# A change to a kernel

A Trainium2 kernel in raw Bass. Each change is traced through the code before it is run; then its result is given, and at the end why.

## The inputs

From the reference program:

~~~python
D_MODEL = 1024
BATCH = 1
SEQ = 1024
DEPTH = 1
N_META = 16
D_MIX = D_MODEL
LRU_WIDTH = D_MIX // 2
LRU_HEADS = 8
LRU_HEAD_DIM = LRU_WIDTH // LRU_HEADS
LRU_CONV = 4
LRU_C = 8.0
MLA_HEADS = 8
QK_NOPE = 64
QK_ROPE = 32
QK_DIM = QK_NOPE + QK_ROPE
V_DIM = (D_MIX - LRU_WIDTH) // MLA_HEADS
Q_LORA = 256
KV_LORA = 128
ROPE_THETA = 10000.0
Q_BLOCK = 128
D_FF = 2816
FFN_CONV = 3
EPS = 1e-6
NEG_INF = -1e30
IN_COLS = 2 * LRU_WIDTH + Q_LORA + KV_LORA + QK_ROPE
kernel_name = "hymba_rglru_mla_convglu_encoder"
_drawn_inputs = setup_inputs
def setup_inputs(seed: int = 0) -> dict:
    key = jax.random.key(seed)
    ks = jax.random.split(key, 32)
    f32 = jnp.float32
    def nrm(k, shape, fan_in):
        return jax.random.normal(k, shape, f32) * (fan_in ** -0.5)
    def gain(k, shape):
        return 1.0 + 0.02 * jax.random.normal(k, shape, f32)
    L = DEPTH
    a0 = jax.random.uniform(ks[10], (L, 2, LRU_WIDTH), f32, 0.9, 0.999)
    return {
        "x": jax.random.normal(ks[0], (BATCH, SEQ, D_MODEL), f32),
        "meta_tokens": jax.random.normal(ks[1], (N_META, D_MODEL), f32),
        "norm_mix_g": gain(ks[2], (L, D_MODEL)),
        "w_in": nrm(ks[3], (L, D_MODEL, IN_COLS), D_MODEL),
        "conv_lru_w": nrm(ks[4], (L, LRU_CONV, LRU_WIDTH), LRU_CONV),
        "conv_lru_b": 0.01 * jax.random.normal(ks[5], (L, LRU_WIDTH), f32),
        "lru_w_a": nrm(ks[6], (L, 2, LRU_HEADS, LRU_HEAD_DIM, LRU_HEAD_DIM), LRU_HEAD_DIM),
        "lru_b_a": 0.1 * jax.random.normal(ks[7], (L, 2, LRU_WIDTH), f32),
        "lru_w_x": nrm(ks[8], (L, 2, LRU_HEADS, LRU_HEAD_DIM, LRU_HEAD_DIM), LRU_HEAD_DIM),
        "lru_b_x": 0.1 * jax.random.normal(ks[9], (L, 2, LRU_WIDTH), f32),
        "lru_lambda": jnp.log(a0) - jnp.log1p(-a0),
        "lru_gate_g": gain(ks[11], (L, LRU_WIDTH)),
        "q_latent_g": gain(ks[12], (L, Q_LORA)),
        "w_uq": nrm(ks[13], (L, Q_LORA, MLA_HEADS * QK_DIM), Q_LORA),
        "kv_latent_g": gain(ks[14], (L, KV_LORA)),
        "w_ukv": nrm(ks[15], (L, KV_LORA, MLA_HEADS * (QK_NOPE + V_DIM)), KV_LORA),
        "q_norm_g": gain(ks[16], (L, QK_DIM)),
        "k_norm_g": gain(ks[17], (L, QK_DIM)),
        "mla_out_g": gain(ks[18], (L, MLA_HEADS * V_DIM)),
        "w_out": nrm(ks[19], (L, D_MIX, D_MODEL), D_MIX),
        "norm_ffn_g": gain(ks[20], (L, D_MODEL)),
        "w_ffn_up": nrm(ks[21], (L, D_MODEL, 2 * D_FF), D_MODEL),
        "conv_ffn_w": nrm(ks[22], (L, FFN_CONV, D_FF), FFN_CONV),
        "conv_ffn_b": 0.01 * jax.random.normal(ks[23], (L, D_FF), f32),
        "w_ffn_down": nrm(ks[24], (L, D_FF, D_MODEL), D_FF),
    }
def setup_inputs(seed=0):
    import zlib
    import numpy as np
    out = dict(_drawn_inputs(seed))
    spreads = {}
    factors = {'lru_b_a': 4.846,
     'lru_b_x': 3.138,
     'lru_gate_g': 5.191,
     'q_latent_g': 5.53,
     'kv_latent_g': 3.043,
     'q_norm_g': 5.045,
     'k_norm_g': 5.48,
     'mla_out_g': 5.512,
     'norm_ffn_g': 5.176,
     'conv_ffn_b': 8.0}
    for name, (base, spread) in spreads.items():
        noise = np.random.default_rng([zlib.crc32(name.encode()), seed]).standard_normal(out[name].shape)
        drawn = base * np.exp(spread * noise) if base else spread * noise
        out[name] = __import__('jax').numpy.asarray(drawn.astype(out[name].dtype))
    for name, factor in factors.items():
        out[name] = (out[name] * factor).astype(out[name].dtype)
    return out
~~~

## The kernel

This version passes the check below. Parts that the changes do not touch are left out, as marked.

~~~python
from contextlib import ExitStack
import numpy as np
import concourse.bass as bass
from concourse import mybir
F32 = mybir.dt.float32
F32R = mybir.dt.float32r
ACT = mybir.ActivationFunctionType
ALU = mybir.AluOpType
AX = mybir.AxisListType
P = 128
D = 1024
KD = D // P
META = 16
SEQ = 1024
T = META + SEQ
XT = SEQ // P
NT = XT + 1
# ... lines 18 to 21 left out
HEADS = 8
NOPE, ROPE = 64, 32
QK = NOPE + ROPE
VD = 64
# ... lines 26 to 53 left out
def f32(ap):
    return ap.bitcast(F32)
# ... lines 56 to 62 left out
def split_products(nc, out, w_h, w_l, x_h, x_l, first, last):
    nc.tensor.matmul(out, w_h, x_h, start=first, stop=False)
    nc.tensor.matmul(out, w_h, x_l, start=False, stop=False)
    return nc.tensor.matmul(out, w_l, x_h, start=False, stop=last)
# ... lines 67 to 102 left out
def front_phase(nc, place, con, yl, qk, v, bank, dram, sem):
    par, ident, ones, stat = con["par"], con["ident"], con["ones"], con["stat"]
# ... lines 105 to 143 left out
    v_q, r_kv, v_pe = lt[:, 0:NT], lt[:, 16:16 + NT], lt[:, 32:32 + NT]
# ... lines 145 to 188 left out
    def rows(i):
        return token_rows(i)[0]
# ... lines 191 to 201 left out
    def kv_heads(i):
        return kv_ps(i).rearrange("p (h d) -> p h d", d=NOPE + VD)
    def by_bank(ap):
        return ap.rearrange("p (b h) d -> p b h d", b=2)
    with nc.Block() as block:
# ... lines 207 to 261 left out
        def _(pool):
            nc.gpsimd.memset(con["ones"], 1.0).then_inc(sem["ones"], 1)
# ... lines 264 to 266 left out
            cs = con["rope_c"].unsqueeze(2).broadcast_to((P, NT, 2, ROPE))
# ... lines 268 to 270 left out
            nc.gpsimd.tensor_tensor(cg, cs, g, ALU.mult).then_inc(sem["tables"], 1)
# ... lines 272 to 278 left out
            for n, ts in PARTS:
                x, c, s = kpe[0:n, ts], cg[0:n, ts, 1], sg[0:n, ts, 1]
                nc.gpsimd.tensor_tensor(kr[0:n, ts], x, c, ALU.mult).then_inc(sem["kpe_rope"], 1)
# ... lines 282 to 286 left out
            for n, ts in PARTS:
                nc.gpsimd.tensor_tensor(kr[0:n, ts], kr[0:n, ts], kx[0:n, ts], ALU.add).then_inc(sem["kpe_rope"], 1)
# ... lines 289 to 292 left out
            for i in range(NT):
                n, b = rows(i), i % 2
                pool.wait_ge(sem["roped"], 3 * i + 3)
                nc.gpsimd.tensor_tensor(ra[b][0:n], ra[b][0:n], rp[b][0:n], ALU.add).then_inc(sem["rope_sum"], 1)
                pool.wait_ge(sem["head_rstd"], i + 1)
                rq, rk = (stat[0:n, b, 32 + 8 * w:40 + 8 * w].unsqueeze(2).broadcast_to((n, HEADS, ROPE)) for w in range(2))
# ... lines 299 to 303 left out
        def _(act):
            link = chain(act, sem["act_link"])
            def high_w(n):
                cols = ROPE if tiles[n][0] == "k" else P
                act.wait_ge(sem["w_in"][n % 3], 16 * (n // 3 + 1))
                nc.scalar.activation(w_h[n % 3][:, :, 0:cols], w_raw[n % 3][:, :, 0:cols], ACT.Copy).then_inc(sem["w_hi"], 1)
            def high_gw(f):
                act.wait_ge(sem["gw_in"], 16 * (f + 1))
                nc.scalar.activation(gw_h, gw_raw, ACT.Copy).then_inc(sem["gw_hi"], 1)
# ... lines 313 to 323 left out
            def high_x(j):
                n, t0 = LOADS[j]
                act.wait_ge(sem["x_t"], j + 1)
                nc.scalar.activation(xn_h[:, :, t0:t0 + n], tp(j)[:, :, 0:n], ACT.Copy).then_inc(sem["x_hi"], 1)
# ... lines 328 to 336 left out
            def read_c(k, c):
# ... lines 338 to 342 left out
                nc.scalar.activation(c_h[:, k, c0:c0 + cn], x, ACT.Copy, scale=g).then_inc(sem["c_hi"], 1)
            def high_xc(f):
# ... lines 345 to 348 left out
                nc.scalar.activation(xc_h, xc[f % 2], ACT.Copy).then_inc(sem["xc_hi"], 1)
            def gates(f):
                for d in range(2):
                    if f:
                        act.wait_ge(sem["scanned"], 2 * (f - 1) + d + 1)
                    for w, out in ((0, A[d]), (1, X[d])):
                        hb = con["hb"][:, 4 * f + 2 * d + w:4 * f + 2 * d + w + 1]
                        for c, (c0, cn) in enumerate(CH):
                            wait_unit(act, ("G", f, d, w, c))
                            nc.scalar.activation(out[:, c0:c0 + cn], ps(("G", f, d, w, c))[:, 0:cn], ACT.Tanh,
                                                 bias=hb, scale=0.5).then_inc(sem["read_act"], 1)
            def decay(f, between):
# ... lines 361 to 364 left out
                for d in range(2):
                    nc.scalar.activation(W[d], A[d], ACT.Tanh, bias=p2[d], scale=p2[d]).then_inc(sem["w_tanh"], 1)
# ... lines 367 to 370 left out
                for d in range(2):
                    nc.scalar.activation(A[d], A[d], ACT.Exp, bias=n4[d], scale=n4[d]).then_inc(sem["a_exp"], 1)
# ... lines 373 to 382 left out
            nc.scalar.activation(con["lam_t"][:, 1, :], con["lam_t"][:, 0, :], ACT.Exp, scale=-1.0).then_inc(sem["lam_e"], 1)
# ... lines 384 to 442 left out
            for n, ts in PARTS:
                nc.scalar.activation(psq[0:n, ts], st_ps[0:n, ts, 16:16 + ROPE], ACT.Square).then_inc(sem["pe_sq"], 1)
            for n, ts in PARTS:
                nc.scalar.activation(kpe[0:n, ts], st_ps[0:n, ts, 16:16 + ROPE], ACT.Copy).then_inc(sem["kpe_tm"], 1)
            act.wait_ge(sem["uq_in"], 16)
            nc.scalar.activation(uq_h, uq_raw, ACT.Copy).then_inc(sem["uq_hi"], 1)
            act.wait_ge(sem["ukv_in"], 16)
            nc.scalar.activation(ukv_h, ukv_raw, ACT.Copy).then_inc(sem["ukv_hi"], 1)
# ... lines 451 to 453 left out
            for n, ts in PARTS:
                nc.scalar.activation(r_kv[0:n, ts], r_kv[0:n, ts], ACT.Sqrt).then_inc(sem["kv_std"], 1)
            def head_std(i):
                st = stat[0:rows(i), i % 2]
                act.wait_ge(sem["head_var"], 2 * i + 2)
                nc.scalar.activation(st[:, 16:32], st[:, 16:32], ACT.Sqrt).then_inc(sem["head_std"], 1)
            for i in range(NT):
                n = rows(i)
                act.wait_ge(sem["q_mm"], i + 1)
                if i:
# ... lines 464 to 471 stand in the diff
                else:
                    act.wait_ge(sem["k_summed"], i)
                nc.scalar.activation(ksq[0:n], kv_heads(i)[0:n, :, 0:NOPE], ACT.Square, scale=r_kv[0:n, i:i + 1])\
                  .then_inc(sem["k_squares"], 1)
# ... lines 476 to 482 stand in the diff
            def low_w(n):
                cols = ROPE if tiles[n][0] == "k" else P
                dve.wait_ge(sem["w_hi"], n + 1)
                nc.vector.tensor_tensor(w_l[n % 3][:, :, 0:cols], w_raw[n % 3][:, :, 0:cols], f32(w_h[n % 3][:, :, 0:cols]),
                                        ALU.subtract).then_inc(sem["w_lo"], 1)
            def low_gw(f):
                dve.wait_ge(sem["gw_hi"], f + 1)
                nc.vector.tensor_tensor(gw_l, gw_raw, f32(gw_h), ALU.subtract).then_inc(sem["gw_lo"], 1)
            def var_x(j):
                n, _ = LOADS[j]
                dve.wait_ge(sem["x_sq"], j + 1)
                nc.vector.tensor_scalar(x_ss[0:n, j:j + 1], x_ss[0:n, j:j + 1], 1.0 / D, EPS, ALU.mult, ALU.add)\
# ... lines 495 to 550 left out
            def low_xc(f):
                dve.wait_ge(sem["xc_hi"], f + 1)
                nc.vector.tensor_tensor(xc_l, xc[f % 2], f32(xc_h), ALU.subtract).then_inc(sem["xc_lo"], 1)
# ... lines 554 to 558 left out
            def recurrence(f):
# ... lines 560 to 571 left out
                nc.vector.tensor_tensor(yl[:, f, :], yl[:, f, :], W[1], ALU.add).then_inc(sem["lru_sum"], 1)
# ... lines 573 to 642 left out
            nc.vector.tensor_tensor(uq_l, uq_raw, f32(uq_h), ALU.subtract).then_inc(sem["uq_lo"], 1)
            gate_out(1)
            dve.wait_ge(sem["ukv_hi"], 1)
            nc.vector.tensor_tensor(ukv_l, ukv_raw, f32(ukv_h), ALU.subtract).then_inc(sem["ukv_lo"], 1)
# ... lines 647 to 649 left out
            for n, ts in PARTS:
                nc.vector.reciprocal(r_kv[0:n, ts], r_kv[0:n, ts]).then_inc(sem["kv_rstd"], 1)
            dve.wait_ge(sem["tables"], 3)
            dve.wait_ge(sem["read_dve"], len(dve_reads))
            def rope_parts(i):
                n, b = rows(i), i % 2
                dve.wait_ge(sem["q_squares"], i + 1)
                if i >= 2:
                    dve.wait_ge(sem["rope_done"], i - 1)
                x = q_heads(i)[0:n, :, :, NOPE:QK]
                c, s = (w[0:n, i, 0].unsqueeze(1).unsqueeze(1).broadcast_to((n, 2, HEADS // 2, ROPE)) for w in (cg, sg))
                p = by_bank(rp[b][0:n])
                nc.vector.tensor_tensor(by_bank(ra[b][0:n]), x, c, ALU.mult).then_inc(sem["roped"], 1)
                nc.vector.tensor_tensor(p[:, :, :, 0:half], x[:, :, :, half:], s[:, :, :, 0:half], ALU.mult)\
                  .then_inc(sem["roped"], 1)
                nc.vector.tensor_tensor(p[:, :, :, half:], x[:, :, :, 0:half], s[:, :, :, half:], ALU.mult)\
                  .then_inc(sem["roped"], 1)
            def sum_q(i):
                st = stat[0:rows(i), i % 2]
                dve.wait_ge(sem["q_squares"], i + 1)
                nc.vector.tensor_reduce(st[:, 16:24], qsq[0:rows(i)], AX.X, ALU.add).then_inc(sem["q_summed"], 1)
            def sum_k(i):
                st = stat[0:rows(i), i % 2]
                dve.wait_ge(sem["k_squares"], i + 1)
                nc.vector.tensor_reduce(st[:, 24:32], ksq[0:rows(i)], AX.X, ALU.add).then_inc(sem["k_summed"], 1)
            def head_var(i):
                n = rows(i)
                st = stat[0:n, i % 2]
                dve.wait_ge(sem["q_summed"], i + 1)
                nc.vector.tensor_scalar(st[:, 16:24], st[:, 16:24], 1.0 / QK, v_q[0:n, i:i + 1], ALU.mult, ALU.add)\
                  .then_inc(sem["head_var"], 1)
# ... lines 681 to 686 stand in the diff
                dve.wait_ge(sem["head_std"], i + 1)
                if i >= 2:
                    dve.wait_ge(sem["rope_done"], i - 1)
                nc.vector.reciprocal(st[:, 32:48], st[:, 16:32]).then_inc(sem["head_rstd"], 1)
                dve.wait_ge(sem["head_rstd"], i + 1)
# ... lines 692 to 716 stand in the diff
                n = at_unit[u]
                before = last_user(bank_no[n], n)
                if before:
                    wait_read(pe, before)
# ... lines 721 to 754 left out
            def statistics():
                pe.wait_ge(sem["ones"], 1)
# ... lines 757 to 789 left out
            for i in range(NT):
# ... lines 791 to 803 left out
                else:
                    pe.wait_ge(sem["kv_read"], i - 1)
# ... lines 806 to 816 left out
def attention_phase(nc, place, con, qk, v, ym, h_res, wo_raw, bank, dram, sem):
# ... lines 818 to 870 left out
    def before(j):
# ... lines 872 to 889 left out
    def rows(g):
        return P if g % SLOTS < XT else META
    G = HEADS * SLOTS
    def recip_row(eng, h):
        eng.wait_ge(sem["o_read"], h + 1)
        eng.dma_start(rs, o_sb[VD:VD + 1].rearrange("p (a b) -> p a b", b=XT)).then_inc(sem["sums_in"], 16)
# ... lines 896 to 900 left out
        eng.dma_start(rb, dram["recip"].unsqueeze(0).broadcast_to([VD, SEQ])).then_inc(sem["recip_in"], 16)
    with nc.Block() as block:
        @block.sync
        def _(sp):
# ... lines 905 to 917 left out
            for k in range(KD):
                sp.dma_start(wo_raw[k], dram["w_out"][P * k:P * k + P, 0:D // 2]).then_inc(sem["wo_first"], 16)
# ... lines 920 to 922 left out
        def _(pool):
# ... lines 924 to 932 left out
            vt = v[0:META, XT, :].rearrange("p (h d) -> p h d", h=HEADS)
# ... lines 934 to 937 left out
        def _(act):
            def job(j):
# ... lines 940 to 944 left out
                if kind[:2] in ("tq", "tk"):
                    c = int(kind[2])
                    out = (q_h if kind[1] == "q" else k_h)[b]
                    ins = nc.scalar.activation(out[0:QK, 512 * c:512 * c + 512], side[0:QK], ACT.Copy,
                                               scale=gain[kind[1]])
# ... lines 950 to 1009 left out
        def _(dve):
            link = chain(dve, sem["dve_link3"])
            n_hi = [0]
            def job(j):
# ... lines 1014 to 1021 left out
                if kind[:2] in ("tq", "tk"):
                    cs = slice(512 * int(kind[2]), 512 * int(kind[2]) + 512)
# ... lines 1024 to 1051 left out
            for h, s in steps:
# ... lines 1053 to 1056 left out
                def low_half(c):
# ... lines 1058 to 1062 left out
                    cs = slice(512 * c, 512 * c + 512)
# ... lines 1064 to 1082 left out
                if h >= 1 and s == (7 if h < HEADS else 2):
                    dve.wait_ge(sem["recip_in"], 16 * h)
                    nc.vector.tensor_tensor(y_of(h - 1), rb, o_sb[0:VD], ALU.mult).then_inc(sem["y_mul"], 1)
# ... lines 1086 to 1096 left out
        def _(pe):
# ... lines 1098 to 1159 left out
            def scores(g, c):
# ... lines 1161 to 1163 left out
                cs = slice(512 * c, 512 * c + 512)
# ... lines 1165 to 1175 left out
            def pv(g, c):
# ... lines 1177 to 1183 left out
                cs = slice(512 * c, 512 * c + 512)
# ... lines 1185 to 1208 left out
PAIRS = XT // 2
NB = 7
PC = NB * (KD // 2) * P
# ... lines 1212 to 1214 left out
M_XL = M_YM + (KD // 2) * (SEQ + 2) - 2 * PC
M_R2 = M_XL + PAIRS * PC
# ... lines 1217 to 1225 left out
def out_phase(nc, place, con, yl, ym, h, raw0, x_h, x_l, up_raw, s_h, s_l, halo, bank, dram, sem):
# ... lines 1227 to 1248 left out
    par, ident, ones = con["par"], con["ident"], con["ones"]
# ... lines 1250 to 1252 left out
    def rows(i):
        return P if i < XT else 2
# ... lines 1255 to 1258 left out
    def ym_cols(i):
        return slice(P * i, P * i + P) if i < XT else slice(SEQ, SEQ + 2)
# ... lines 1261 to 1264 left out
        if units[u][1] == XT:
            return ymeta_h, ymeta_l
        return y_h[(u - 1) % 2], y_l[(u - 1) % 2]
# ... lines 1268 to 1273 stand in the diff
        return h[:, i, :] if i < XT else hm
    def hn_of(t):
        return hn[t % 2]
# ... lines 1277 to 1279 left out
        return {"b11": a[:, 0:half], "b21": a[:, half:], "b22": b[:, half:], "t1": tb[0], "t3": b[:, 0:half],
                "t2": tb[1], "t4": tb[2]}[name]
    def piece(x, n):
# ... lines 1283 to 1289 stand in the diff
            return []
        if t > NT - 1:
            return list(range(NBLK - 5, NBLK))
# ... lines 1293 to 1296 left out
    with nc.Block() as block:
# ... lines 1298 to 1308 left out
        def _(pool):
            for u in range(LAST):
                c, i = units[u]
                n = rows(i)
                yh, y_lo = y_of(u)
                pool.wait_ge(sem["y_hi"], 2 * u + 1)
                nc.gpsimd.tensor_tensor(y_lo[:, 0:LF, 0:n], yl[:, :, yl_cols(i)], f32(yh[:, 0:LF, 0:n]),
                                        ALU.subtract).then_inc(sem["y_lo"], 1)
                pool.wait_ge(sem["y_hi"], 2 * u + 2)
                nc.gpsimd.tensor_tensor(y_lo[:, LF:, 0:n], ym[:, :, ym_cols(i)], f32(yh[:, LF:, 0:n]),
                                        ALU.subtract).then_inc(sem["y_lo"], 1)
        @block.scalar
        def _(act):
            def split_y(u):
# ... lines 1323 to 1326 left out
                yh = y_of(u)[0]
                nc.scalar.activation(yh[:, 0:LF, 0:n], yl[:, :, yl_cols(i)], ACT.Copy).then_inc(sem["y_hi"], 1)
                nc.scalar.activation(yh[:, LF:, 0:n], ym[:, :, ym_cols(i)], ACT.Copy).then_inc(sem["y_hi"], 1)
            def split_w(m):
# ... lines 1331 to 1336 left out
                nc.scalar.activation(wo_h[m // KD][:, k, :], raw_of(m), ACT.Copy, scale=g).then_inc(sem["wo_hi"], 1)
# ... lines 1338 to 1342 left out
            for k in range(KD):
# ... lines 1344 to 1351 left out
                else:
                    nc.scalar.activation(ysq[k % 2][:, 0:2], ym[:, k - LF, SEQ:], ACT.Square).then_inc(sem["ysq"], 1)
                    nc.scalar.activation(ysq[k % 2][:, 2:], ym[:, k - LF, 0:SEQ], ACT.Square).then_inc(sem["ysq"], 1)
# ... lines 1355 to 1358 left out
            def square_h(t):
                i = units[NT + t][1]
                n = rows(i)
                act.wait_ge(sem["h_done"], 2 * (NT + t) + 2)
# ... lines 1363 to 1366 left out
                nc.scalar.activation(hn_of(t)[0:n], res(i)[0:n], ACT.Square, accum_out=ss2[0:n, t:t + 1]).then_inc(sem["h_sq"], 1)
# ... lines 1368 to 1371 left out
            def high_h(n):
# ... lines 1373 to 1375 left out
                if n == 2 * NB:
                    act.wait_ge(sem["y_lo"], Y_ALL)
                nc.scalar.activation(piece(x_h, n), block_ps(n), ACT.Copy).then_inc(sem["hn_hi"], 1)
# ... lines 1379 to 1401 left out
            nc.scalar.activation(halo, bank(0)[:, 0:2 * KD].rearrange("p (k n) -> p k n", n=2)[:, :, 1], ACT.Copy)\
              .then_inc(sem["halo_in"], 1)
        @block.vector
        def _(dve):
# ... lines 1406 to 1417 left out
            for k in range(KD):
# ... lines 1419 to 1422 left out
                else:
                    dve.wait_ge(sem["ysum"], k)
                    nc.vector.tensor_tensor(ysum[w], ysum[w], ysq[k % 2], ALU.add).then_inc(sem["ysum"], 1)
            dve.wait_ge(sem["yss_mm"], 1)
            ss = side[:, 0:4 * NT].rearrange("p (i t) -> p i t", t=2)[:, :, 0]
            nc.vector.tensor_scalar(r_y[:, 0:2 * XT], ss[:, 0:2 * XT], 1.0 / LRU, EPS, ALU.mult, ALU.add)\
              .then_inc(sem["y_var"], 1)
            nc.vector.tensor_scalar(r_y[0:2, 2 * XT:], ss[0:2, 2 * XT:], 1.0 / LRU, EPS, ALU.mult, ALU.add)\
# ... lines 1431 to 1435 left out
            def add_groups(u):
                c, i = units[u]
                n = rows(i)
                cs = slice(half * c, half * c + half)
# ... lines 1440 to 1446 stand in the diff
            def var_h(t):
                n = rows(units[NT + t][1])
                dve.wait_ge(sem["h_sq"], t + 1)
                nc.vector.tensor_scalar(ss2[0:n, t:t + 1], ss2[0:n, t:t + 1], 1.0 / D, EPS, ALU.mult, ALU.add)\
                  .then_inc(sem["h_var"], 1)
            def normalise(t):
                i = units[NT + t][1]
                n = rows(i)
                dve.wait_ge(sem["h_std"], t + 1)
                link(nc.vector.reciprocal(r2[0:n, t:t + 1], ss2[0:n, t:t + 1]))
                nc.vector.scalar_tensor_tensor(out=hn_of(t)[0:n], in0=res(i)[0:n], scalar=r2[0:n, t:t + 1], in1=fg[0:n],
                                               op0=ALU.mult, op1=ALU.mult).then_inc(sem["hn"], 1)
            def token_sums(p):
# ... lines 1460 to 1463 left out
                nc.vector.tensor_tensor(tb[0], b[:, 0:half], a[:, 0:half], ALU.subtract).then_inc(sem["tok_sum"], 1)
                dve.wait_ge(sem["tok_sum"], 4 * p + 1)
                nc.vector.tensor_tensor(b[:, 0:half], b[:, half:], b[:, 0:half], ALU.subtract).then_inc(sem["tok_sum"], 1)
                nc.vector.tensor_tensor(tb[1], b[:, half:], tb[0], ALU.subtract).then_inc(sem["tok_sum"], 1)
                dve.wait_ge(sem["tok_sum"], 4 * p + 3)
                nc.vector.tensor_tensor(tb[2], a[:, half:], tb[1], ALU.subtract).then_inc(sem["tok_sum"], 1)
            def low_h(n):
                dve.wait_ge(sem["hn_hi"], n + 1)
                if n == 2 * NB:
                    dve.wait_ge(sem["y_lo"], Y_ALL)
                if n == 3 * NB:
                    dve.wait_ge(sem["wo_mm"], 2 * NT)
                nc.vector.tensor_tensor(piece(x_l, n), block_ps(n), f32(piece(x_h, n)), ALU.subtract)\
                  .then_inc(sem["hn_lo"], 1)
# ... lines 1478 to 1481 left out
            for t in range(NT):
# ... lines 1483 to 1494 left out
                if t == 1:
                    dve.wait_ge(sem["up_hi"], 1)
                    nc.vector.tensor_tensor(s_l[0], up_raw[:, 0].rearrange("p (k n) -> p k n", k=4), f32(s_h[0]),
                                            ALU.subtract).then_inc(sem["up_lo"], 1)
        @block.tensor
        def _(pe):
            def transpose_block(n):
                p, b = divmod(n, NB)
                if BLOCKS[b][0] == "b":
# ... lines 1504 to 1511 stand in the diff
                ins.then_inc(sem["hn_t"], 1)
            for u, (c, i) in enumerate(units):
# ... lines 1514 to 1521 stand in the diff
                    pe.wait_ge(sem["y_var"], 2)
                for k in range(KD):
# ... lines 1524 to 1530 stand in the diff
                    if k % 2 and k // 2 < len(blocks):
                        transpose_block(blocks[k // 2])
                if u == 2:
                    pe.wait_ge(sem["ysum"], KD)
                    for j in range(NT):
                        m = rows(j)
                        for w in range(2):
                            o = side[0:m, 2 * (2 * j + w):2 * (2 * j + w) + 2]
                            ins = nc.tensor.matmul(o, ysum[w][:, cols(j)], ones[:, 0:2], start=True, stop=True)
# ... lines 1540 to 1543 left out
            pe.wait_ge(sem["h_done"], 4 * NT)
# ... lines 1545 to 1547 left out
def ffn_phase(nc, place, con, h, x_h, x_l, up_raw, s_h, s_l, halo, bank, dram, out, sem):
# ... lines 1549 to 1557 left out
    dn_h, dn_l, dn_raw, a_h, a_l = [], [], [], [], []
    for e in range(2):
        dn_h.append(place(f"dn_h{e}", at, (D,), F32R)); at += D
        dn_l.append(place(f"dn_l{e}", at, (D,), F32R))
        dn_raw.append(place(f"dn_raw{e}", at, (D,))); at += D
        a_h.append(place(f"a_h{e}", at, (SEQ,), F32R)); at += SEQ
        a_l.append(place(f"a_l{e}", at, (SEQ,), F32R)); at += SEQ
# ... lines 1565 to 1570 stand in the diff
    GROUPS = NFF // 2
    NU = 2 * XT
    raw = [up_raw[:, b].rearrange("p (k n) -> p k n", k=4) for b in range(4)]
# ... lines 1574 to 1585 left out
    def acc(j, a):
        b = PRODUCTS[j][2]
        return bank(a if b == 0 else b)
# ... lines 1589 to 1594 stand in the diff
        return 14 * g + 7 * a + n
    def sums(g, a, n):
        return 8 * g + 4 * a + n
# ... lines 1598 to 1601 left out
    def reads(g, n):
        return NU * g + n + 1
    def ready(eng, name, value):
        if not isinstance(value, int) or value > 0:
            eng.wait_ge(sem[name], value)
# ... lines 1607 to 1611 left out
    with nc.Block() as block:
        @block.sync
        def _(sp):
# ... lines 1615 to 1639 left out
            for n in range(NU):
                i, c = TILES[n // 2], n % 2
                sp.wait_ge(sem["dn_read"], reads(GROUPS - 1, n + 1))
# ... lines 1643 to 1646 left out
        def _(pool):
            def low_down(g):
                for e in range(2):
                    pool.wait_ge(sem["dn_hi"], 2 * g + e + 1)
                    nc.gpsimd.tensor_tensor(dn_l[e], dn_raw[e], f32(dn_h[e]), ALU.subtract).then_inc(sem["dn_lo"], 1)
# ... lines 1652 to 1654 left out
        def _(act):
            def col(name, i):
                return par[:, bass.ds(COLS[name] + i, 1)]
            def high(slot, x):
                nc.scalar.activation(s_h[slot], x, ACT.Copy).then_inc(sem["up_hi"], 1)
# ... lines 1660 to 1672 left out
            def high_s2(g, a):
                ready(act, "pr_mm", products(g, a, 0))
                ready(act, "up_sum", sums(g, a, SUM_S2))
                high(2, raw[A11])
            def high_s3(g, a):
                ready(act, "pr_mm", products(g, a, P1))
                ready(act, "up_sum", sums(g, a, SUM_S3))
                high(0, raw[A21])
            def high_a22(g, a):
                ready(act, "pr_mm", products(g, a, P6))
                raw_in(A22, g, a)
                high(2, raw[A22])
            def high_s4(g, a):
                ready(act, "pr_mm", products(g, a, P2))
                ready(act, "up_sum", sums(g, a, SUM_S4))
# ... lines 1688 to 1694 stand in the diff
                    ready(act, "dn_mm", NU * g)
                nc.scalar.activation(part(a_h, A_ORDER[n]), part(cv, A_ORDER[n]), ACT.Copy).then_inc(sem["a_hi"], 1)
            def high_down(g):
                for e in range(2):
                    act.wait_ge(sem["dn_in"][e], 16 * g + 16)
                    nc.scalar.activation(dn_h[e], dn_raw[e], ACT.Copy).then_inc(sem["dn_hi"], 1)
            def tap(g, m):
                ready(act, "acc_dve", dve_reads(g, 0, E12))
                if m == 0:
# ... lines 1704 to 1710 stand in the diff
                nc.scalar.activation(cv[m], gs[m][:, 1:1 + SEQ], ACT.Identity, scale=col("ffn_w", 6 * g + 3 * m),
                                     bias=col("ffn_b", 2 * g + m)).then_inc(sem["conv_a"], 1)
            def silu(g, m):
                act.wait_ge(sem["conv2"], 2 * g + m + 1)
                nc.scalar.activation(cv[m], cv[m], ACT.Silu).then_inc(sem["silu"], 1)
            def unit(g, a, down=None, act_of=None, more=True):
                if act_of is not None:
                    for n in range(4):
# ... lines 1719 to 1725 stand in the diff
                read(g, a, P5, 1, "22")
                high_a22(g, a)
                read(g, a, P6, 2, "12")
# ... lines 1729 to 1761 left out
        def _(dve):
            for m in range(2):
                ins = nc.vector.memset(gs[m][:, SEQ + 2:SEQ + 4], 0.0)
            ins.then_inc(sem["dn_read"], 1)
            dve.wait_ge(sem["dn_read"], 1)
            def col(name, i):
                return par[:, bass.ds(COLS[name] + i, 1)]
            def low(slot, x, count):
                dve.wait_ge(sem["up_hi"], count)
                nc.vector.tensor_tensor(s_l[slot], x, f32(s_h[slot]), ALU.subtract).then_inc(sem["up_lo"], 1)
            def low_a11(g, a):
                low(0, raw[A11], splits(g, a, N_A11))
            def sum_s1(g, a):
# ... lines 1775 to 1777 left out
                nc.vector.tensor_tensor(s1, raw[A21], raw[A22], ALU.add).then_inc(sem["up_sum"], 1)
            def sum_s3(g, a):
# ... lines 1780 to 1782 left out
                nc.vector.tensor_tensor(raw[A21], raw[A11], raw[A21], ALU.subtract).then_inc(sem["up_sum"], 1)
            def sum_s2(g, a):
                dve.wait_ge(sem["up_sum"], sums(g, a, SUM_S3))
                dve.wait_ge(sem["up_lo"], splits(g, a, N_A11))
                nc.vector.tensor_tensor(raw[A11], s1, raw[A11], ALU.subtract).then_inc(sem["up_sum"], 1)
# ... lines 1788 to 1792 left out
            def sum_s4(g, a):
# ... lines 1794 to 1796 left out
                nc.vector.tensor_tensor(raw[A12], raw[A12], raw[A11], ALU.subtract).then_inc(sem["up_sum"], 1)
# ... lines 1798 to 1805 left out
            def halo_part(g, c):
# ... lines 1807 to 1815 left out
                for k in range(4):
                    x, s = blocks[:, :, P * k:P * k + P], halo[:, 4 * c + k:4 * c + k + 1]
                    if c == 0 and k == 0:
                        ins = nc.vector.tensor_scalar(hacc, x, s, None, ALU.mult)
                    else:
                        dve.wait_ge(sem["halo_sum"], 8 * g + 4 * c + k)
                        ins = nc.vector.scalar_tensor_tensor(out=hacc, in0=x, scalar=s, in1=hacc, op0=ALU.mult, op1=ALU.add)
                    ins.then_inc(sem["halo_sum"], 1)
# ... lines 1824 to 1836 stand in the diff
                      .then_inc(sem["prod"], 1)
            def low_act(g, n):
                q = A_ORDER[n]
                dve.wait_ge(sem["a_hi"], 4 * g + n + 1)
                nc.vector.tensor_tensor(part(a_l, q), part(cv, q), f32(part(a_h, q)), ALU.subtract).then_inc(sem["a_lo"], 1)
            def taps(g, m, k):
# ... lines 1843 to 1845 left out
                nc.vector.scalar_tensor_tensor(out=cv[m], in0=gs[m][:, 1 + k:1 + k + SEQ],
                                               scalar=col("ffn_w", 6 * g + 3 * m + k), in1=cv[m], op0=ALU.mult, op1=ALU.add)\
                  .then_inc(sem["conv_b" if k == 1 else "conv2"], 1)
            def add_down(g, n):
                i, c = TILES[n // 2], n % 2
                r = h[:, i, 512 * c:512 * c + 512]
# ... lines 1852 to 1858 stand in the diff
                        add_down(g, n)
            def unit(g, a, act_of=None, down=None, more=True):
# ... lines 1861 to 1937 left out
        def _(pe):
            def bank_free(g, a, j):
                if j == 0:
                    if a == 0:
# ... lines 1942 to 1947 stand in the diff
                    ready(pe, "acc_act", act_reads(g, a, R1))
                if j == 3:
                    ready(pe, "acc_dve", dve_reads(g, 0, E11) if a else dve_reads(g - 1, 1, E11))
                if j == 4:
                    ready(pe, "acc_act", act_reads(g, a, R2))
                if j == 5:
                    ready(pe, "acc_act", act_reads(g, a, R5))
                if j == 6:
                    ready(pe, "acc_dve", dve_reads(g, a, E22))
            def unit(g, a):
                for j, (slot, name, _, fresh) in enumerate(PRODUCTS):
                    pe.wait_ge(sem["up_lo"], splits(g, a, NEEDS[j]))
                    bank_free(g, a, j)
                    o = acc(j, a).rearrange("p (i n) -> p i n", i=PAIRS)
# ... lines 1962 to 1966 left out
                            ins = nc.tensor.matmul(o, s[slot][:, k], xs[w], start=fresh and k == 0 and n == 0,
                                                   stop=k == 3 and n == 2, skip_group_check=not fresh)
# ... lines 1969 to 1977 stand in the diff
                    if n == 0:
                        pe.wait_ge(sem["dn_lo"], 2 * g + 2)
                        pe.wait_ge(sem["a_lo"], 4 * g + 3)
                    if n == 8:
# ... lines 1982 to 1990 stand in the diff
                unit(g, 0)
                unit(g, 1)
# ... lines 1993 to 2013 left out
def build(nc, dram, out):
    with ExitStack() as ctx:
        place = Place(nc)
        con = constants(place)
        sem = {n: ctx.enter_context(nc.semaphore(n)) for n in SEMS}
# ... lines 2019 to 2024 left out
        def bank(b, n=1):
            return all_banks[:, 512 * b:512 * (b + n)]
# ... lines 2027 to 2029 left out
        front_phase(nc, place, con, yl, qk, v, bank, dram, sem)
# ... lines 2031 to 2033 left out
        attention_phase(nc, place, con, qk, v, ym, h, wo_raw, bank, dram, sem)
        x_h, x_l, up_raw, s_h, s_l = norm_maps(place)
        halo = place("halo", con["late"], (KD,))
        out_phase(nc, place, con, yl, ym, h, wo_raw, x_h, x_l, up_raw, s_h, s_l, halo, bank, dram, sem)
        ffn_phase(nc, place, con, h, x_h, x_l, up_raw, s_h, s_l, halo, bank, dram, out, sem)
# ... lines 2039 to 2100 left out
~~~

## The check

Each version is built for the chip and then run in the instruction-level simulator with its race detector on. The run must end, and the outputs must be finite and agree with the reference within bounds. A version can fail by a data race, a semaphore race, a deadlock, NaN or inf, wrong values, a read of memory that it has not written, or a refusal by the build. The simulator fills memory that was never written with NaN and refuses most reads of bytes that still belong to an earlier tile. The race detector takes semaphore waits and drains, with what follows from them, as order. Queue order serves between TensorE's matmuls and transposes, except in the row-tile case below; on another engine it does not order a compute instruction's write after an earlier compute instruction's read, whatever the distance. It also counts as data races, when nothing orders them, two engines on one PSUM bank and 32-partition quadrant, reads included; two matmuls from different row tiles of one tiling mode into one bank and quadrant; and two Pool instructions in which different Q7 cores both read or both write the same 16 partitions, the cores being counted from each operand's start partition. A wait on an engine's compute instruction covers its earlier compute instructions. Most reads of SBUF or PSUM bytes last written under another tensor's name are refused, padding included.

## Change 1, to the kernel above

~~~diff
--- before.py
+++ after.py
@@ -464,8 +464,6 @@
                     act.wait_ge(sem["q_summed"], i)
                 nc.scalar.activation(qsq[0:n].rearrange("p (b h) d -> p b (h d)", b=2), q_ps(i)[0:n], ACT.Square)\
                   .then_inc(sem["q_squares"], 1)
-                if i:
-                    head_std(i - 1)
                 act.wait_ge(sem["kv_mm"], i + 1)
                 if i == 0:
                     act.wait_ge(sem["kv_rstd"], 2)
@@ -476,7 +474,7 @@
                 vt = v[0:n, i, :].rearrange("p (h d) -> p h d", h=HEADS)
                 nc.scalar.activation(vt[:, :, VD:2 * VD], kv_heads(i)[0:n, :, NOPE:], ACT.Copy, scale=r_kv[0:n, i:i + 1])\
                   .then_inc(sem["v_hi"], 1)
-            head_std(NT - 1)
+                head_std(i)
         @block.vector
         def _(dve):
             link = chain(dve, sem["dve_link"])
@@ -681,6 +679,12 @@
                 dve.wait_ge(sem["k_summed"], i + 1)
                 nc.vector.tensor_scalar(st[:, 24:32], st[:, 24:32], v_pe[0:n, i:i + 1], 1.0 / QK, ALU.add, ALU.mult)\
                   .then_inc(sem["head_var"], 1)
+            def low_v(i):
+                n = rows(i)
+                dve.wait_ge(sem["v_hi"], i + 1)
+                vt = v[0:n, i, :].rearrange("p (h d) -> p h d", h=HEADS)
+                nc.vector.scalar_tensor_tensor(out=vt[:, :, 0:VD], in0=kv_heads(i)[0:n, :, NOPE:], scalar=r_kv[0:n, i:i + 1],
+                                               in1=f32(vt[:, :, VD:2 * VD]), op0=ALU.mult, op1=ALU.subtract)
             def scale(i):
                 n, b = rows(i), i % 2
                 st = stat[0:n, b]
@@ -692,25 +696,17 @@
                 x = qk[0:n, i, 0:NQ].rearrange("p (b h d) -> p b h d", b=2, d=QK)[:, :, :, 0:NOPE]
                 rq = st[:, 32:40].rearrange("p (b h) -> p b h", b=2).unsqueeze(3).broadcast_to((n, 2, HEADS // 2, NOPE))
                 nc.vector.tensor_tensor(x, q_heads(i)[0:n, :, :, 0:NOPE], rq, ALU.mult).then_inc(sem["q_scaled"], 1)
-                r = r_kv[0:n, i:i + 1]
                 x = qk[0:n, i, NQ:].rearrange("p (h d) -> p h d", d=QK)[:, :, 0:NOPE]
                 rk = st[:, 40:48].unsqueeze(2).broadcast_to((n, HEADS, NOPE))
-                nc.vector.scalar_tensor_tensor(out=x, in0=kv_heads(i)[0:n, :, 0:NOPE], scalar=r, in1=rk,
-                                               op0=ALU.mult, op1=ALU.mult)
-                dve.wait_ge(sem["v_hi"], i + 1)
-                vt = v[0:n, i, :].rearrange("p (h d) -> p h d", h=HEADS)
-                nc.vector.scalar_tensor_tensor(out=vt[:, :, 0:VD], in0=kv_heads(i)[0:n, :, NOPE:], scalar=r,
-                                               in1=f32(vt[:, :, VD:2 * VD]), op0=ALU.mult, op1=ALU.subtract)\
-                  .then_inc(sem["kv_read"], 1)
-            for i in range(NT + 1):
-                if i < NT:
-                    rope_parts(i)
-                    sum_q(i)
-                if i:
-                    scale(i - 1)
-                if i < NT:
-                    sum_k(i)
-                    head_var(i)
+                nc.vector.scalar_tensor_tensor(out=x, in0=kv_heads(i)[0:n, :, 0:NOPE], scalar=r_kv[0:n, i:i + 1], in1=rk,
+                                               op0=ALU.mult, op1=ALU.mult).then_inc(sem["kv_read"], 1)
+            for i in range(NT):
+                rope_parts(i)
+                sum_q(i)
+                sum_k(i)
+                head_var(i)
+                low_v(i)
+                scale(i)
         @block.tensor
         def _(pe):
             def free_bank(u):
@@ -1268,6 +1264,8 @@
     def y_count(u):
         return 2 if units[u][1] == XT else 2 * u + 2
     Y_ALL = 2 * LAST
+    def pair_of(u):
+        return 2 * (u % 3) if u < NT else 2 * (u % 2)
     def raw_of(m):
         return raw0[m] if m < KD else raw1[m % 4]
     def res(i):
@@ -1283,7 +1281,7 @@
         p, b = divmod(n, NB)
         return x[:, PAIRS - 1 - p, b, :]
     def block_ps(n):
-        return bank(6 + n % 2)
+        return bank(4 + n % 4)
     NBLK = PAIRS * NB
     def blocks_in(t):
         if t < 2:
@@ -1440,7 +1438,7 @@
                 dve.wait_ge(sem["wo_mm"], u + 1)
                 for w in range(2):
                     r = r_y[0:n, 2 * i + w:2 * i + w + 1]
-                    nc.vector.scalar_tensor_tensor(out=res(i)[0:n, cs], in0=bank(2 * (u % 3) + w)[0:n], scalar=r,
+                    nc.vector.scalar_tensor_tensor(out=res(i)[0:n, cs], in0=bank(pair_of(u) + w)[0:n], scalar=r,
                                                    in1=res(i)[0:n, cs], op0=ALU.mult, op1=ALU.add)\
                       .then_inc(sem["h_done"], 1)
                     dve.wait_ge(sem["h_done"], 2 * u + w + 1)
@@ -1504,8 +1502,10 @@
                     pe.wait_ge(sem["hn"], 2 * p + (1 if b < 2 else 2))
                 else:
                     pe.wait_ge(sem["tok_sum"], 4 * p + b - 2)
-                if n >= 2:
-                    pe.wait_ge(sem["hn_lo"], n - 1)
+                if n >= 4:
+                    pe.wait_ge(sem["hn_lo"], n - 3)
+                else:
+                    pe.wait_ge(sem["h_done"], 2 * NT)
                 x = source(n)
                 for k in range(4):
                     ins = nc.tensor.transpose(block_ps(n)[:, P * k:P * k + P], x[:, P * k:P * k + P], ident)
@@ -1514,8 +1514,9 @@
                 n = rows(i)
                 yh, y_lo = y_of(u)
                 pe.wait_ge(sem["y_lo"], y_count(u))
-                if u >= 3:
-                    pe.wait_ge(sem["h_done"], 2 * (u - 2))
+                before = [m for m in range(u) if pair_of(m) == pair_of(u)]
+                if before:
+                    pe.wait_ge(sem["h_done"], 2 * (before[-1] + 1))
                 t = u - NT
                 blocks = blocks_in(t)
                 if t == 2:
@@ -1524,7 +1525,7 @@
                     if u == 0 or (c == 1 and u == NT):
                         pe.wait_ge(sem["wo_lo"], KD * c + k + 1)
                     w = k // LF
-                    ins = split_products(nc, bank(2 * (u % 3) + w)[0:n], yh[:, k, 0:n], y_lo[:, k, 0:n],
+                    ins = split_products(nc, bank(pair_of(u) + w)[0:n], yh[:, k, 0:n], y_lo[:, k, 0:n],
                                          wo_h[c][:, k, :], wo_l[c][:, k, :], k % LF == 0, k % LF == LF - 1)
                     if k == KD - 1:
                         ins.then_inc(sem["wo_mm"], 1)
@@ -1565,6 +1566,7 @@
     gs = [place("gate0", M_R1, (SEQ + 4,)), place("gate1", at, (SEQ + 4,))]; at += SEQ + 8
     cv = [place(f"gate_conv{e}", at + SEQ * e, (SEQ,)) for e in range(2)]; at += 2 * SEQ
     assert at <= WORDS and M_R1 + 1544 <= M_XL, at
+    up_first = [place(f"up_first{e}", M_R2 + 3072 + 2560 + (2 * D + 2 * SEQ) * e + 2 * D, (SEQ,)) for e in range(2)]
     hacc = place("halo_acc", con["late"] + 8, (2, P))
     par, ones = con["par"], con["ones"]
     HALF = SEQ // 2
@@ -1589,6 +1591,8 @@
     def part(x, q, o=0):
         m, c = PLACES[q]
         return x[m][:, o + HALF * c:o + HALF * c + HALF]
+    def target(g, a, q):
+        return part(up_first, q) if a and isinstance(g, int) and g == 0 else part(gs, q, 2)
     def products(g, a, n):
         return 14 * g + 7 * a + n
     def splits(g, a, n):
@@ -1688,7 +1692,7 @@
                 high(3, raw[A12])
             def read(g, a, n, j, q):
                 ready(act, "pr_mm", products(g, a, n))
-                nc.scalar.activation(part(gs, q, 2), acc(j, a), ACT.Copy).then_inc(sem["acc_act"], 1)
+                nc.scalar.activation(target(g, a, q), acc(j, a), ACT.Copy).then_inc(sem["acc_act"], 1)
             def high_act(g, n):
                 ready(act, "prod", 4 * g + n + 1)
                 if n == 0:
@@ -1704,7 +1708,7 @@
                     ready(act, "a_lo", 4 * g)
                     act.wait_ge(sem["halo_mm"], g + 1)
                     for e in range(2):
-                        nc.scalar.activation(gs[e][:, 1:2], bank(4)[:, 2 * e:2 * e + 1], ACT.Copy).then_inc(sem["halo_in"], 1)
+                        nc.scalar.activation(gs[e][:, 1:2], bank(1)[:, 2 * e:2 * e + 1], ACT.Copy).then_inc(sem["halo_in"], 1)
                     act.wait_ge(sem["halo_in"], 2 * g + 3)
                 else:
                     act.wait_ge(sem["acc_act"], act_reads(g, 0, R21))
@@ -1719,7 +1723,8 @@
                         high_act(act_of, n)
                 high_s3(g, a)
                 if a:
-                    ready(act, "conv2", 2 * g + 2)
+                    if not isinstance(g, int) or g:
+                        act.wait_ge(sem["conv2"], 2 * g + 2)
                 else:
                     ready(act, "prod", 4 * g)
                 read(g, a, P1, 0, "11")
@@ -1824,13 +1829,13 @@
             def evacuate(g, a, n, j, q):
                 ready(dve, "pr_mm", products(g, a, n))
                 ready(dve, "acc_act", act_reads(g, a, {"11": R1, "22": R5, "12": R2}[q]))
-                nc.vector.tensor_tensor(part(gs, q, 2), acc(j, a), part(gs, q, 2), ALU.add).then_inc(sem["acc_dve"], 1)
+                nc.vector.tensor_tensor(target(g, a, q), acc(j, a), target(g, a, q), ALU.add).then_inc(sem["acc_dve"], 1)
             def product(g, n):
                 q = A_ORDER[n]
                 if n < 3:
                     dve.wait_ge(sem["silu"], 2 * g + 1 + PLACES[q][0])
                     dve.wait_ge(sem["acc_dve"], dve_reads(g, 1, n + 1))
-                    nc.vector.tensor_tensor(part(cv, q), part(gs, q, 2), part(cv, q), ALU.mult).then_inc(sem["prod"], 1)
+                    nc.vector.tensor_tensor(part(cv, q), target(g, 1, q), part(cv, q), ALU.mult).then_inc(sem["prod"], 1)
                 else:
                     ready(dve, "pr_mm", products(g, 1, P4))
                     nc.vector.tensor_tensor(part(cv, q), acc(6, 1), part(cv, q), ALU.mult)\
@@ -1852,7 +1857,7 @@
                 if n == 0:
                     dve.wait_ge(sem["dn_read"], reads(g, 0))
                 dve.wait_ge(sem["dn_mm"], NU * g + n + 1)
-                nc.vector.tensor_tensor(r, bank(5 + n % 3), r, ALU.add).then_inc(sem["dn_read"], 1)
+                nc.vector.tensor_tensor(r, bank(4 + n % 4), r, ALU.add).then_inc(sem["dn_read"], 1)
             def add_some(g, ns):
                 if g is not None:
                     for n in ns:
@@ -1942,6 +1947,7 @@
                         ready(pe, "acc_act", act_reads(g - 1, 0, R21))
                     else:
                         ready(pe, "prod", 4 * g)
+                        pe.wait_ge(sem["halo_in"], 2 * g + 3)
                 if j == 1:
                     ready(pe, "acc_dve", dve_reads(g, 0, E12) if a else dve_reads(g - 1, 1, E12))
                 if j == 2:
@@ -1969,9 +1975,9 @@
                     ins.then_inc(sem["pr_mm"], 1)
                     if a == 0 and j == 3:
                         pe.wait_ge(sem["halo_sum"], 8 * g + 8)
-                        pe.wait_ge(sem["halo_in"], 2 * g + 1)
+                        ready(pe, "prod", 4 * g)
                         for m in range(2):
-                            ins = nc.tensor.matmul(bank(4)[:, 2 * m:2 * m + 2], hacc[:, m, :], ones[:, 0:2], start=True, stop=True)
+                            ins = nc.tensor.matmul(bank(1)[:, 2 * m:2 * m + 2], hacc[:, m, :], ones[:, 0:2], start=True, stop=True)
                         ins.then_inc(sem["halo_mm"], 1)
             def down(g, s):
                 for n in range(8 * s, 8 * s + 8):
@@ -1982,9 +1988,9 @@
                         pe.wait_ge(sem["a_lo"], 4 * g + 4)
                     i, c = TILES[n // 2], n % 2
                     ts, cs = slice(P * i, P * i + P), slice(512 * c, 512 * c + 512)
-                    pe.wait_ge(sem["dn_read"], reads(g, max(n - 2, 0)))
+                    pe.wait_ge(sem["dn_read"], reads(g, max(n - 3, 0)))
                     for e in range(2):
-                        ins = split_products(nc, bank(5 + n % 3), a_h[e][:, ts], a_l[e][:, ts], dn_h[e][:, cs],
+                        ins = split_products(nc, bank(4 + n % 4), a_h[e][:, ts], a_l[e][:, ts], dn_h[e][:, cs],
                                              dn_l[e][:, cs], e == 0, e == 1)
                     ins.then_inc(sem["dn_mm"], 1)
             def first(g):
~~~

### Trace

1. The diff in order.
- ACT, front phase: `head_std` moves from one tile late to the end of the same tile (`stat`, `head_var`, `head_std`).
- DVE, front phase: the low half of v becomes `low_v(i)` with no increment, and `kv_read` moves to the k multiply. The loop loses its one-tile skew.
- Out phase: `pair_of` picks the product banks, transposes rotate over banks 4 to 7, and the waits on `hn_lo` and `h_done` are recounted.
- FFN: `up_first` tensors take group 0's up projection. The halo matmul moves from bank 4 to bank 1, with new waits on `prod` and `halo_in`.
- FFN down products: they rotate over banks 4 to 7, with `max(n - 3, 0)`.

2. Front phase: can ACT and DVE block each other? For tile i, ACT issues q squares, k squares, the v copy, then `head_std(i)` on `head_var` 2i+2. DVE issues `rope_parts` (on `q_squares`), `sum_q`, `sum_k` (on `k_squares`), `head_var`, `low_v` (on `v_hi` i+1), then `scale` (on `head_std` i+1). For i=0, `head_var` reaches 2 without `head_std`, ACT then gives `head_std` 1, and `scale(0)` runs. Tile 8 needs `head_var` 18 and gets it. No cycle appears.

3. Does `kv_read` still free the KV banks? `low_v(i)` reads them without an increment, but the k multiply is a later DVE instruction and carries `.then_inc(sem["kv_read"], 1)`. A wait on it covers `low_v(i)`. The count stays one per tile, so PE's `kv_read` i-1 means tiles 0..i-2 as before.

4. Write after read on DVE. The reciprocal of tile i writes `st[:, 32:48]`, which the q and k multiplies of tile i-2 read. Queue order alone does not serve here. The chain is `head_std(i)`, after ACT's `kv_mm` i+1, after PE's `kv_read` i-1, after the k multiply of i-2. Pool's reads are covered by `rope_done` i-1. `sum_q(i)` overwrites columns 16:24, last read by the reciprocal of i-2, on whose `head_rstd` DVE already waited. `ksq` and `qsq` keep their `k_summed` and `q_summed` waits.

5. Bank sharing between ACT and DVE in the front phase. New overlap: `scale(i)` reads q(i) and kv(i) while ACT squares q(i+1). In the old order q(i+1) was consumed by `rope_parts(i+1)` before `scale(i)` read q(i) and kv(i), so the three were live together and cannot share storage. After that, ACT reads kv(i+1), which the old loop also overlapped with `scale(i)`. `low_v(i)` itself waits for ACT's last read of kv(i). Its operands are one PSUM tensor, an SBUF tensor and a pointer scalar, which is legal.

6. Out phase, product banks. Units 0..8 use 0,2,4,0,2,4,0,2,4. Unit 9 uses pair 2: `before[-1]` is 7, so it waits `h_done` 16. Unit 10 uses pair 0: `before` ends at 6, wait 14. Unit 11 uses pair 2 after unit 9: wait 20. Unit 17 uses pair 2 after 15: wait 32. Each `h_done` pair is the DVE read of both banks of that unit, so the counts are right. Unit 11 now needs 20 where it needed 18. Its first transpose already needs `hn` 1, hence `h_done` of unit 9; `add_groups(9)` waits only for `wo_mm` 10. The later DVE order is partly left out, but unit u needing unit u-2's sum matches what its transposes need at units 11 and 13.

7. Out phase, transpose banks. Banks 4 and 5 last held unit 8. Blocks 0..3 wait `h_done` 2*NT = 18, which is units 0..8 read. Block 4 returns to bank 4 and waits `hn_lo` 1, the low half of block 0; `low_h` waits `hn_hi`, so ACT's read is covered as well. Block 27 waits 24, covering block 23. Could `side` still be in use? Its yss sums were read before `y_var`, and PE waits `y_var` 2 ahead of the transposes. Near the end, `low_h(21)` needs `wo_mm` 18. Blocks from 23 on come from `blocks_in` only past the last unit, and block 22 needs `hn_lo` 19, so unit 17 can finish.

8. FFN, down banks. n=0..3 wait `reads(g, 0)` = 16g+1, all of the previous group. n=4 waits 16g+2, which is n=0's read plus the initial memset increment. n=15 waits for 12 reads and reuses n=11's bank. `add_down` uses the same `4 + n % 4`, and 16 is a multiple of 4. Bank 4 no longer carries the halo.

9. FFN, halo in bank 1. `acc` maps bank 0 to `a`, so bank 1 belongs to unit a=1. Its last read in group g-1 is `product(g-1, 3)`. PE waits `prod` 4g before the halo matmul. New cycle? ACT's `read(g, 0, P1, ...)` already follows `prod` 4g, and PE's j=2 waits for that read, so by j=3 the value is there. `PRODUCTS` is left out; the bank-free waits fit two further banks and give no other user of bank 1 in a=0.

10. Unit (g,1), j=0 must not overwrite the halo before ACT copies it. `pe.wait_ge(sem["halo_in"], 2 * g + 3)` closes that: the out phase gives 1, each group 2, so group 0 gives 3. Does `tap(g, 0)` sit behind unit (g,1)? For later groups ACT waits `conv2` 2g+2 before the first a=1 read, and `conv2` needs the taps. `high_s3` goes ahead of that wait but inside `unit`; the taps' call site is left out. The removed PE wait `halo_in` 2g+1 is implied by the previous group's 2(g-1)+3.

11. `up_first`: who owns those bytes? Per e, `dn_h` takes D, `dn_l` and `dn_raw` share D, then come `a_h` and `a_l`. The stride is 2D+2SEQ and `a_h` is at 2D, so the new tensors match `a_h` if the left-out base is `M_R2 + 3072 + 2560`. ACT writes them before DVE adds (`acc_act`) and multiplies (`acc_dve`). `high_act(0, n)` overwrites one part after `prod` n+1, exactly the part that `product(0, n)` read. Part "21" takes `acc(6, 1)`, never `up_first`. `a_h` is rewritten under its own name before any read.

12. Is dropping `conv2` for g=0 safe? The reads now leave `gs` alone while the taps read it. Group 1's first write to `gs` waits `prod` 4, which follows silu and so `conv2`. One risk remains: if `product` for group 0 ran with a register g, `target` would pick `gs`. Its call site is left out, and no printed line shows that.

13. Weighing. No printed line gives a race, cycle or wrong count. The riskiest new access is the halo in bank 1, closed by `prod` 4g before it and `halo_in` 2g+3 after it; the `up_first` overlay comes next, closed by `high_act`'s wait on `prod`. The forecast is a pass, with doubt left on the unseen base and call sites.

Verdict before the run: it passes the check (chance of passing: 77 in 100).

### Result

The version passed the check.

## Why change 1 passed

A near version deadlocked:

~~~text
DeadlockException: Deadlock detected!
simulate(): machine quiescent with 68 timeline(s) still parked — deadlock:
  core 0 I-6206: parked on SemWait { wait: SyncWait { sync_type: semaphore, id: 190, ant_name: Some("wo_lo"), wait_mode: sem_ge_imm, wait_value: Some(9), wait_reg: None }, receive_overhead_ns: 0 }
  core 0 I-6236: parked on SemWait { wait: SyncWait { sync_type: semaphore, id: 193, ant_name: Some("y_hi"), wait_mode: sem_ge_imm, wait_value: Some(9), wait_reg: None }, receive_overhead_ns: 35 }
[cut]
~~~

From that version to this one:

~~~diff
--- before.py
+++ after.py
@@ -1265,4 +1265,6 @@
         return 2 if units[u][1] == XT else 2 * u + 2
     Y_ALL = 2 * LAST
+    def pair_of(u):
+        return 2 * (u % 3) if u < NT else 2 * (u % 2)
     def raw_of(m):
         return raw0[m] if m < KD else raw1[m % 4]
@@ -1437,5 +1439,5 @@
                 for w in range(2):
                     r = r_y[0:n, 2 * i + w:2 * i + w + 1]
-                    nc.vector.scalar_tensor_tensor(out=res(i)[0:n, cs], in0=bank(2 * (u % 2) + w)[0:n], scalar=r,
+                    nc.vector.scalar_tensor_tensor(out=res(i)[0:n, cs], in0=bank(pair_of(u) + w)[0:n], scalar=r,
                                                    in1=res(i)[0:n, cs], op0=ALU.mult, op1=ALU.add)\
                       .then_inc(sem["h_done"], 1)
@@ -1503,4 +1505,6 @@
                 if n >= 4:
                     pe.wait_ge(sem["hn_lo"], n - 3)
+                else:
+                    pe.wait_ge(sem["h_done"], 2 * NT)
                 x = source(n)
                 for k in range(4):
@@ -1511,6 +1515,7 @@
                 yh, y_lo = y_of(u)
                 pe.wait_ge(sem["y_lo"], y_count(u))
-                if u >= 2:
-                    pe.wait_ge(sem["h_done"], 2 * (u - 1))
+                before = [m for m in range(u) if pair_of(m) == pair_of(u)]
+                if before:
+                    pe.wait_ge(sem["h_done"], 2 * (before[-1] + 1))
                 t = u - NT
                 blocks = blocks_in(t)
@@ -1521,5 +1526,5 @@
                         pe.wait_ge(sem["wo_lo"], KD * c + k + 1)
                     w = k // LF
-                    ins = split_products(nc, bank(2 * (u % 2) + w)[0:n], yh[:, k, 0:n], y_lo[:, k, 0:n],
+                    ins = split_products(nc, bank(pair_of(u) + w)[0:n], yh[:, k, 0:n], y_lo[:, k, 0:n],
                                          wo_h[c][:, k, :], wo_l[c][:, k, :], k % LF == 0, k % LF == LF - 1)
                     if k == KD - 1:
~~~

The easiest place to break is product unit 2 on TensorE. The sums that feed `yss_mm` are issued only after its products, under `if u == 2:`. DVE waits for `yss_mm` before it forms `r_y`, and `add_groups(0)` reads `r_y` before it raises `h_done`.

The near version used two bank pairs and `if u >= 2: pe.wait_ge(sem["h_done"], 2 * (u - 1))`. Unit 2 therefore waited for `h_done` 2, which depended on sums queued behind it: a cycle. Here `pair_of` gives units 0, 1 and 2 the pairs 0, 2 and 4. `before` is empty at unit 2, and the first wait comes at unit 3, after the sums.

The message fits, though it shows only two parked waits and the TensorE one is not among them. `y_hi` 9 is Pool at u = 4. Units 2 and 4 share a y slot, so `split_y(4)` likely waits for unit 2's products; that line is left out. The `wo_lo` 9 waiter cannot be TensorE at unit 9, which needs `y_lo` 20; its line is left out too.

The rule comes from the code: a wait on one queue must not depend on an increment issued later on that queue.

The trace in hindsight. The forecast was right. Step 6 recounts correctly (unit 9 waits 16, unit 10 waits 14, unit 11 waits 20, unit 17 waits 32), but it treats the waits as bank protection and never asks what `h_done` needs at units 2 and 3. Step 7 mentions the yss sums only as bank users. The chain from the sums through `r_y` to `h_done`, the one the near version closed into a cycle, is thus untested, and step 13 ranks other places as riskiest. Steps 9 to 12 rested in part on left-out lines: `PRODUCTS`, the taps' call site, the base of `a_h` and the call site of `product`. The pass settles those for the simulator only; chip not run.

To carry over. When a change alters how many PSUM bank pairs rotate, check at the first unit that waits for a free pair whether the awaited increment depends on work which the same TensorE queue issues later.
